# A change to a kernel

A Trainium2 kernel in raw Bass. Each change is traced through the code before it is run; then its result is given, and at the end why.

## The inputs

From the reference program:

~~~python
D_MODEL = 2048
BATCH = 1
SEQ = 256
DEPTH = 1
GRID_W = 64
CTX_LEN = 256
EPS = 1e-6
RWKV_HEADS = 16
RWKV_HEAD = 64
RWKV_DIM = RWKV_HEADS * RWKV_HEAD
DECAY_LORA = 96
AAA_LORA = 96
GATE_LORA = 256
N_DIR = 2
DECAY_SCALE = math.exp(-0.5)
LNX_EPS = 64e-5
MLA_HEADS = 16
Q_LORA = 512
KV_LORA = 512
QK_NOPE = 128
QK_ROPE = 64
V_HEAD = 128
ROPE_THETA = 10000.0
ATTN_SCALE = (QK_NOPE + QK_ROPE) ** -0.5
Q_BLOCK = 128
D_FF = 5632
CONV_W = 3
N_BRANCH = 2
RWKV_IN = 3 * RWKV_DIM + N_DIR * DECAY_LORA + N_DIR * AAA_LORA + GATE_LORA
MLA_IN = Q_LORA + KV_LORA + QK_ROPE
GATE_IN = N_BRANCH * D_MODEL
D_IN = RWKV_IN + MLA_IN + GATE_IN
RWKV_SPLITS = [RWKV_DIM, 2 * RWKV_DIM, 3 * RWKV_DIM,
               3 * RWKV_DIM + N_DIR * DECAY_LORA,
               3 * RWKV_DIM + N_DIR * (DECAY_LORA + AAA_LORA)]
DEPTH_2 = 2
D_MIX = D_MODEL
SSD_WIDTH = D_MIX // 2
SSD_HEAD_DIM = 64
SSD_HEADS = SSD_WIDTH // SSD_HEAD_DIM
SSD_GROUPS = 2
SSD_STATE = 128
SSD_CONV = 4
def setup_inputs(seed=0):
    out = dict(first_inputs(seed))
    for name, value in second_inputs(seed + 1).items():
        if name != "x":
            out[name + "_2"] = value
    return out
def setup_inputs(seed=0):
    import zlib
    import numpy as np
    out = dict(_drawn_inputs(seed))
    spreads = {}
    factors = {'norm_mix_pre': 4.386,
     'norm_mix_post': 7.419,
     'norm_ffn_pre': 6.316,
     'norm_ffn_post': 8.0,
     'rwkv_k_k': 6.653,
     'rwkv_k_a': 5.606,
     'rwkv_lnx_w': 8.0,
     'rwkv_lnx_b': 7.663,
     'mla_q_norm': 8.0,
     'mla_kv_norm': 8.0,
     'gate_b': 8.0,
     'ffn_conv_b': 8.0,
     'norm_w_2': 3.899,
     'ssd_conv_b_2': 4.838,
     'ssd_norm_w_2': 6.78,
     'cfm_conv_b_2': 8.0,
     'cfm_ln_w_2': 8.0,
     'cfm_ln_b_2': 8.0,
     'att_q_norm_w_2': 8.0,
     'att_k_norm_w_2': 8.0,
     'att_lambda_q1_2': 8.0,
     'att_lambda_k1_2': 8.0,
     'att_lambda_q2_2': 5.026,
     'att_lambda_k2_2': 3.764,
     'att_subln_w_2': 8.0,
     'ssd_d_2': 64.0}
    for name, (base, spread) in spreads.items():
        noise = np.random.default_rng([zlib.crc32(name.encode()), seed]).standard_normal(out[name].shape)
        drawn = base * np.exp(spread * noise) if base else spread * noise
        out[name] = __import__('jax').numpy.asarray(drawn.astype(out[name].dtype))
    for name, factor in factors.items():
        out[name] = (out[name] * factor).astype(out[name].dtype)
    return out
~~~

## The kernel

This version passes the check below. Parts that the changes do not touch are left out, as marked.

~~~python
import math
from contextlib import ExitStack, contextmanager
import numpy as np
import concourse.bass as bass
from concourse import mybir
F32 = mybir.dt.float32
ACT = mybir.ActivationFunctionType
ALU = mybir.AluOpType
AX = mybir.AxisListType.X
P = 128
T = 256
D = 2048
DC = D // P
EPS = 1e-6
R_DIM, R_HEADS, R_HEAD = 1024, 16, 64
RC = R_DIM // P
# ... lines 17 to 20 left out
ATTN_SCALE = (NOPE + ROPE) ** -0.5
FF = 5632
FB = FF // 512
FC = FF // P
DEPTH_2 = 2
S_HEADS, S_STATE = 16, 128
CFM_K = 31
A_HEADS = 4
SLOTS = 4
GATE_EARLY = 28
WK = 4
TILE = WK * 512
def _tiles(w):
    k, n = w.shape
    kp, npad = -(-k // 512) * 512, -(-n // 512) * 512
    if (kp, npad) != (k, n):
        wp = np.zeros((kp, npad), np.float32)
        wp[:k, :n] = w
        w = wp
    t = w.reshape(kp // 512, WK, P, npad // 512, 512).transpose(3, 0, 2, 1, 4)
    return t.reshape(-1, P, TILE)
def _columns(v):
    v = np.asarray(v)
    return v.reshape(-1, P).T
def _pack_weights(a):
# ... lines 46 to 51 left out
    for j in range(4):
        out += [_tiles(ada[:, D + 512 * j:D + 512 * (j + 1)]), _tiles(ada[:, 512 * j:512 * (j + 1)])]
    kv = lambda n: _tiles(w[:, R_DIM + 512 * n:R_DIM + 512 * (n + 1)])
    out += [kv(2), kv(1), _tiles(w[:, 0:R_DIM // 2]), kv(3), _tiles(w[:, o:o + 4 * DLORA])]
    out += [_tiles(w[:, r_in + Q_LORA:r_in + Q_LORA + KV_LORA]), _tiles(w[:, r_in:r_in + Q_LORA]), _tiles(w[:, R_DIM // 2:R_DIM])]
    uq = a['mla_w_uq'][0].reshape(Q_LORA, M_HEADS, NOPE + ROPE)
    ukv = a['mla_w_ukv'][0].reshape(KV_LORA, M_HEADS, NOPE + VH)
    for g in range(M_HEADS // 4):
        h = slice(4 * g, 4 * g + 4)
# ... lines 61 to 68 stand in the diff
        xbc, s = 1024, 1024 + 1536
        z, x, bc = w[:, :xbc], w[:, xbc:xbc + 1024], w[:, xbc + 1024:s]
# ... lines 71 to 76 stand in the diff
def _pack_gates(a):
    m_in = a['w_in'][0].shape[1] - 2 * D
    w = a['w_in'][0][0:D // 2, m_in:m_in + GATE_EARLY * P]
    return w.reshape(2, WK, P, GATE_EARLY, P).transpose(3, 0, 2, 1, 4).reshape(2 * GATE_EARLY, P, WK * P)
def _pack_front(a):
    o = 3 * R_DIM
    w = a['w_in'][0]
    r_in = o + 4 * DLORA + GLORA
    m_in = r_in + Q_LORA + KV_LORA + ROPE
    kpe = w[:, m_in - ROPE:m_in]
    first = _tiles(w[:, R_DIM:R_DIM + 512])
    second = _tiles(np.concatenate([w[:, o + 4 * DLORA:r_in], kpe, kpe], 1))
    return np.stack([first, second], 1).reshape(8, P, TILE)
POOL_CHUNKS = (0,)
ARENA = 43480
COLS = [('w0', 2 * RC), ('a0', 2 * RC), ('k_k', RC), ('k_a', RC), ('r_k', RC), ('lnx_w', RC), ('lnx_b', RC),
        ('mu_r', RC), ('mu_kv', 2 * RC), ('mu_wa', 4), ('mu_g', 2), ('b_ada', 96),
# ... lines 94 to 106 left out
def _pack_columns(a):
    pad = lambda v: np.concatenate([v, np.zeros((v.shape[0], P - v.shape[1]), np.float32)], 1).reshape(-1)
# ... lines 109 to 111 left out
    parts = {
        'w0': a['rwkv_w0'][0], 'a0': a['rwkv_a0'][0], 'k_k': a['rwkv_k_k'][0], 'k_a': a['rwkv_k_a'][0],
        'r_k': a['rwkv_r_k'][0], 'lnx_w': a['rwkv_lnx_w'][0], 'lnx_b': a['rwkv_lnx_b'][0],
        'mu_r': mu[:R_DIM], 'mu_kv': mu[R_DIM:o], 'mu_wa': pad(mu[o:o + 4 * DLORA].reshape(4, DLORA)),
# ... lines 116 to 119 left out
    return np.concatenate([_columns(np.asarray(parts[n]).reshape(-1)) for n, _ in COLS], 1)
# ... lines 121 to 184 left out
class Line:
    def __init__(self, sem):
        self.sem, self.count, self.turn = sem, {}, {}
    def _value(self, key):
        n = self.count.get(key, 0)
        if key in self.turn:
            i, per = self.turn[key]
            return i * per + n
        return n
    def up(self, eng, by=1):
        key = ('inc', id(eng))
        self.count[key] = self.count.get(key, 0) + by
        return by
    def now(self, eng):
        return self._value(('inc', id(eng)))
    def due(self, eng, by=1):
        key = ('wait', id(eng))
        self.count[key] = self.count.get(key, 0) + by
        return self._value(key)
@contextmanager
def turns(eng, n, per):
    with eng.Fori(0, n) as i:
        before = {}
        for line, k in per.items():
            for role in ('inc', 'wait'):
                key = (role, id(eng))
                before[line, key] = line.count.get(key, 0)
                line.turn[key] = (i, k)
        yield i
        for (line, key), was in before.items():
            moved = line.count.get(key, 0) - was
            assert moved in (0, per[line]), (line.sem, key, moved, per[line])
            if moved:
                line.count[key] = was + moved * n
            del line.turn[key]
def build_program(nc, A, out):
    ctx = ExitStack()
    with ctx:
        ring = ctx.enter_context(nc.sbuf_tensor("ring", [P, SLOTS, WK, 512], F32))
# ... lines 224 to 227 left out
        adac = ctx.enter_context(nc.sbuf_tensor("adac", [P, 96, 2], F32))
        small = ctx.enter_context(nc.sbuf_tensor("small", [P, 64], F32))
        arena = ctx.enter_context(nc.sbuf_tensor("arena", [P, ARENA], F32))
        ps = ctx.enter_context(nc.psum_tensor("ps", [P, 8, 512], F32))
        A = {**A, **{k: nc.dram_tensor(k, [P, DC * T], F32, kind="Internal").ap() for k in ("keep_h", "keep_o")},
# ... lines 233 to 235 left out
        V, S, G, M = nc.vector, nc.scalar, nc.gpsimd, nc.tensor
        def line(name):
            return Line(ctx.enter_context(nc.semaphore(name)))
        def view(off, *dims):
            n = int(np.prod(dims))
            assert off + n <= ARENA, (off, dims)
            v = arena[:, off:off + n]
            if len(dims) == 1:
                return v
            names = "abcde"[:len(dims)]
            return v.rearrange(f"p ({' '.join(names)}) -> p {' '.join(names)}",
                               **{x: d for x, d in zip(names, dims)})
# ... lines 248 to 255 left out
        def K(name, i=0, n=1):
            at = COL[name][0]
            return col[:, at + i:at + i + n]
        def spread(c, *shape):
            return c.unsqueeze(len(c.shape)).to_broadcast([P, *shape])
        def over(m, n, *shape):
            return m.unsqueeze(1).to_broadcast([P, n, *shape])
        dve_step, act_step, pool_step = line("dve_step"), line("act_step"), line("pool_step")
        stage_end = line("stage_end")
        stages = [0]
        filled = [line(f"slot_filled_{s}") for s in range(SLOTS)]
        slot_left = line("tile_left")
        tile_at = [0]
# ... lines 269 to 298 left out
        def per_tiles(n):
            assert n % SLOTS == 0
            return {slot_left: n, **{f: 16 * n // SLOTS for f in filled}}
        def take_tile(pe):
            s = tile_at[0] % SLOTS
            tile_at[0] += 1
            pe.wait_ge(filled[s].sem, filled[s].due(pe, 16))
            return s
        def took(pe, n, k):
            tile_at[0] += n * (k - 1)
        class Banks:
# ... lines 310 to 312 left out
            def per(self, k=1):
                return {x: k for x in self.full + self.free}
        def column_block(pe, b, half, ktiles, moving, subs=((0, 128), (128, 128), (256, 128), (384, 128)), extra=None,
# ... lines 316 to 319 left out
            for kt in range(ktiles):
                if kt < len(before):
                    before[kt]()
                slot = take_tile(pe)
# ... lines 324 to 346 left out
        def rms(X, chunks, width, feats, sq, rstd, bank=0):
            step = max(1, chunks // 4)
# ... lines 349 to 375 left out
        rr = view(16384, RC, T)
# ... lines 377 to 394 left out
        def load_small(a):
            first = 2 * P + 2
# ... lines 397 to 415 left out
        def front_pe(p):
            p.wait_ge(c_ready.sem, 1)
            def ada_tile(g, kt):
                slot = take_tile(p)
# ... lines 420 to 508 left out
        def front_dve(v):
# ... lines 510 to 518 left out
            def step(ins):
                ins.then_inc(dve_step.sem, dve_step.up(v))
                v.wait_ge(dve_step.sem, dve_step.now(v))
# ... lines 522 to 544 left out
            def columns(g, at):
                v.wait_ge(col_mm.sem, g + 1)
                bias = K('b_ada', at, 4).unsqueeze(2).to_broadcast([P, 4, 2])
# ... lines 548 to 576 left out
        def shift(eng, step, X, parts, segs, mu, tmp):
            E = eng
            X, tmp = X[0:parts], tmp[0:parts]
# ... lines 580 to 611 left out
        def late_sums(v, first, last):
            for n in range(first, last):
                s, b, kt = n % LATE_SLOTS, n // 4, n % 4
                v.wait_ge(late_in[s].sem, late_in[s].due(v, 16))
                for k in range(WK):
# ... lines 617 to 619 left out
                    else:
                        v.wait_ge(late_summed.sem, late_summed.now(v))
                        ins = V.scalar_tensor_tensor(part[:, b], late[:, s, k], c, part[:, b], ALU.mult, ALU.add)
# ... lines 623 to 784 left out
        def mla_pe(p):
            slot_of = {}
            def unit(g, u):
# ... lines 788 to 792 left out
                bank = unit_bank(u)
# ... lines 794 to 799 left out
                first = u in ("qr", "qn0", "kn0", "v0")
                if first:
                    slot_of[u[0:2]] = take_tile(p)
                slot = slot_of[u[0] + u[1]] if u[0] != "v" else slot_of["v0"]
# ... lines 804 to 855 left out
            def values(g, h):
                n, bank = 4 * g + h, out_bank(g, h)
# ... lines 858 to 899 left out
        def mla_act(a):
# ... lines 901 to 904 left out
            def exps(g, h):
                b0 = score_banks(g, h)
                a.wait_ge(s_max.sem, 4 * g + h + 1)
                for qt in range(2):
                    ins = S.activation(pr[:, h % 2, qt], ps[:, b0 + qt, :], ACT.Exp,
                                       bias=mx[:, h % 2, 2 + qt:3 + qt], scale=ATTN_SCALE,
# ... lines 911 to 936 left out
        def mla_dve(v):
            def unit_move(g, u):
                b, bank = g % 2, unit_bank(u)
# ... lines 940 to 1015 left out
        HF = 4
        JOBS = 8
        y_acc, k_acc = view(0, RC, T), view(2048, RC, T)
        upw = view(4096, 2, 2, R_DIM)
        RB = 20992
# ... lines 1021 to 1053 left out
        ev = {n: x.sem for n, x in L.items()}
        up_in, rw_zero, ring_free, v_kept = line("up_in"), line("rw_zero"), line("ring_free"), line("v_kept")
        STEPS, LATER = ("z5", "x5", "x5", "z6"), ("fin", "fin", "u", "u")
        GATE_GROUPS = [(0, 4, ("own",) * 4, "own"), (0, 5, ("own",) * 4, "own")]
# ... lines 1058 to 1099 left out
        def rw_sp(sp, first_tiles):
            scr, scr_y, scr_t = A['pack'], A['pack_y'], A['pack_t']
            def load_gates(i):
                for k in range(4):
                    if i > 0:
                        sp.wait_ge(piece_mm.sem, 4 * i - 3 + k)
                    src, dst = A['gates'][4 * i + k], gate_slot(i, k)
                    if len(dst.shape) == 4:
                        src, dst = src.rearrange("p (a c) -> p a c", a=2), dst.rearrange("p a b c -> p a (b c)")
                    else:
                        dst = dst.rearrange("p k n -> p (k n)")
# ... lines 1111 to 1115 left out
            def gates_before(n):
# ... lines 1117 to 1125 left out
                first = gates_by(n, "own") + gates_by(n, "fin") if n > 0 else gates_by(0, "own")[1:]
# ... lines 1127 to 1176 left out
        def rw_pe(p):
            vtok = lambda n, x, h: kv[:, RC + n % 2 * HF + h % 4,
                                      n // 4 * T + x * P + h // 4 * 64:n // 4 * T + x * P + h // 4 * 64 + 64]
            def values():
                p.wait_ge(rw_zero.sem, 3)
                for g in range(8):
                    bank = 1 + g % 7
# ... lines 1184 to 1307 left out
            def gate_pieces(n, spot):
                for i in gates_of(n):
                    bank, spots = GATE_GROUPS[i][1:3]
# ... lines 1311 to 1455 left out
            for n in range(JOBS):
                more = n + 1 < JOBS
# ... lines 1458 to 1492 left out
        def rw_act(a):
# ... lines 1494 to 1506 left out
            def decays(n):
# ... lines 1508 to 1510 left out
                for x in range(2):
                    t = slice(x * P, (x + 1) * P)
                    first, last = (0, P) if direction(n, x) == 0 else (P, 0)
# ... lines 1514 to 1521 left out
            def key_rates(n):
                s, hf, q, i, b = job(n)
                a.wait_ge(ev['a_in'], n + 1)
                for c in range(HF):
                    f = hf * HF + c
                    ins = S.activation(KT[:, b, c], BT[:, b, c], ACT.Identity, scale=K('k_a', f),
                                       bias=one_less[:, f:f + 1])
# ... lines 1529 to 1596 left out
            for n in range(JOBS):
                more = n + 1 < JOBS
# ... lines 1599 to 1634 left out
        def rw_dve(v):
            def step(ins):
                ins.then_inc(dve_step.sem, dve_step.up(v))
                v.wait_ge(dve_step.sem, dve_step.now(v))
# ... lines 1639 to 1650 left out
            def own_keys(q, b0):
                v.wait_ge(ev['kkb_mm'], q + 1)
                for c in range(RC):
                    ins = V.scalar_tensor_tensor(kk_of[q][:, c], kv[:, c, q * T:(q + 1) * T], K('k_k', c),
# ... lines 1655 to 1690 left out
                v.sem_inc(ev['kt_ready'], 1)
# ... lines 1692 to 1718 left out
            def substitute(n, rows):
# ... lines 1720 to 1722 left out
                for j in rows:
# ... lines 1724 to 1729 left out
                    ins = V.tensor_tensor(pk[:, 0:j, j + 1:32], pk[:, 0:j, j + 1:32], t, ALU.add)
# ... lines 1731 to 1747 left out
                    V.tensor_tensor(st, st, spread(fr[:, b, x], HF, 64), ALU.mult).then_inc(ev['s_in'], 1)
                v.wait_ge(ev['s_in'], 2 * n + 2)
            def outputs(n):
                s, hf, q, i, b = job(n)
                y = [y_acc[:, hf * HF:hf * HF + HF, x * P:(x + 1) * P] for x in range(2)]
                bank = lambda k: ps[:, k, :].rearrange("p (c t) -> p c t", c=HF)
                for x in range(2 if i == 1 else 0):
                    v.wait_ge(ev['sr_mm'], 2 * (n - 4) + x + 1)
                    V.tensor_tensor(y[x], y[x], bank(4 + x), ALU.add).then_inc(ev['sr_in'], 1)
                for x in range(2):
                    v.wait_ge(ev['sr_in'], 2 * (n - 4) + 2)
                    v.wait_ge(ev['y_mm'], 2 * (n - 4) + x + 1)
                    V.tensor_tensor(y[x], y[x], bank(2 + x), ALU.add).then_inc(ev['y_in'], 1)
# ... lines 1761 to 1770 left out
            for n in range(JOBS):
                more = n + 1 < JOBS
# ... lines 1773 to 1789 left out
        po = {n: after_front(f"post_{n}") for n in (
# ... lines 1791 to 1795 left out
        bon = view(10240, RC, T)
# ... lines 1797 to 1806 left out
        def merge_pe(p):
# ... lines 1808 to 1815 left out
            def bonuses():
                p.wait_ge(hx_late_in.sem, 16)
                p.wait_ge(po['centred'].sem, 1)
                p.wait_ge(po['bonus'].sem, 1)
                by_head(bon, po['bonus_mm'])
            def variances():
                p.wait_ge(po['squares'].sem, 1)
                p.wait_ge(po['bonus_in'].sem, 1)
# ... lines 1824 to 1826 left out
                mm.then_inc(po['var_mm'].sem, 1)
            def roots():
                p.wait_ge(po['inv_in'].sem, 1)
                for c in range(RC):
                    mm = M.matmul(ps[:, c // 2, c % 2 * T:(c % 2 + 1) * T], headT[:, c], rs16, start=True, stop=True)
                mm.then_inc(po['rs_mm'].sem, 1)
            def gate_products():
                p.wait_ge(po['gls'].sem, 1)
                p.wait_ge(g2_in.sem, 16)
                p.wait_ge(po['scaled'].sem, 1)
# ... lines 1837 to 1840 left out
                mm.then_inc(po['gate_mm'].sem, 1)
            p.wait_ge(ev['sr_in'], 8)
            p.sem_inc(bm.free[1].sem, bm.free[1].up(p))
            column_block(p, bm, 1, 4, lambda kc: gate_h_late[:, kc] if kc < RC else hx_late[:, kc - RC],
# ... lines 1845 to 1853 left out
            p.wait_ge(po['yr_in'].sem, 1)
# ... lines 1855 to 1859 left out
        def merge_act(a):
            def sigmoids(b, src):
                for c in range(4):
                    ins = S.activation(gp[:, 4 * b + c], src(c), ACT.Sigmoid, bias=K('gate_b', 4 * b + c))
                ins.then_inc(gate_in.sem, 1)
            S.activation(gl[:], gl[:], ACT.Sigmoid).then_inc(po['gls'].sem, 1)
            a.wait_ge(ev['y_mm'], 8)
            a.dma_start(vx, A['keep_v'].rearrange("p (c t) -> p c t", c=RC)).then_inc(vx_in.sem, 16)
# ... lines 1868 to 1871 left out
            a.wait_ge(po['centred'].sem, 1)
            S.activation(ysq[:], yc[:], ACT.Square).then_inc(po['squares'].sem, 1)
            a.wait_ge(po['bonus_in'].sem, 1)
            for c in range(RC):
                ins = S.activation(bon[:, c], bon[:, c], ACT.Identity, bias=K('lnx_b', c))
            ins.then_inc(po['biased'].sem, 1)
            a.wait_ge(po['var_in'].sem, 1)
            S.activation(rs16, rs16, ACT.Sqrt).then_inc(po['root'].sem, 1)
            a.wait_ge(bm.full[1].sem, 1)
            sigmoids(EARLY_BLOCKS, lambda c: ps[:, 4 + c, 0:T])
            a.wait_ge(gate_in.sem, 1)
            a.sem_inc(bm.free[1].sem, bm.free[1].up(a))
            a.wait_ge(po['rs_mm'].sem, 1)
            a.dma_start(gp[:, 16:GATE_EARLY].rearrange("p c t -> p (c t)"), A['keep_g'][:, 16 * T:GATE_EARLY * T])\
                .then_inc(parts_in[1].sem, 16)
            for b in range(EARLY_BLOCKS):
                a.wait_ge(gate_sum.sem, b + 1)
# ... lines 1889 to 1899 stand in the diff
                full[h] += 1
                v.wait_ge(bm.full[h].sem, full[h])
                return ps[:, 4 * h:4 * h + 4, 0:T]
            def gates(b):
                h = GATE_HALF[b]
                kept = gp[:, 4 * b:4 * b + 4]
                v.wait_ge(parts_in[b // 4].sem, 16)
# ... lines 1907 to 1912 stand in the diff
            v.wait_ge(vx_in.sem, 16)
            V.scalar_tensor_tensor(as4(bon), all4(0), 0.5, as4(vx), ALU.mult, ALU.mult).then_inc(po['bonus_in'].sem, 1)
            v.wait_ge(po['var_mm'].sem, 1)
            V.tensor_scalar(rs16, ps[64:80, 0, 0:T], 1.0 / R_HEAD, LNX_EPS, ALU.mult, ALU.add).then_inc(po['var_in'].sem, 1)
            v.wait_ge(po['root'].sem, 1)
            V.reciprocal(rs16, rs16).then_inc(po['inv_in'].sem, 1)
            v.wait_ge(po['rs_mm'].sem, 1)
            v.wait_ge(po['centred'].sem, 1)
            for c in range(RC):
                ins = V.scalar_tensor_tensor(yc[:, c], ps[:, c // 2, c % 2 * T:(c % 2 + 1) * T], K('lnx_w', c), yc[:, c],
                                             ALU.mult, ALU.mult)
            ins.then_inc(po['scaled'].sem, 1)
            v.wait_ge(po['scaled'].sem, 1)
            v.wait_ge(po['biased'].sem, 1)
            V.tensor_tensor(yc[:], yc[:], bon[:], ALU.add).then_inc(dve_step.sem, dve_step.up(v))
            v.wait_ge(dve_step.sem, dve_step.now(v))
            gates(0)
            v.wait_ge(po['gate_mm'].sem, 1)
            V.tensor_tensor(as4(yR), as4(yc), all4(0), ALU.mult).then_inc(po['yr_in'].sem, 1)
            v.wait_ge(po['yr_in'].sem, 1)
# ... lines 1933 to 1949 left out
        def again(name):
            return Line(spent_left.pop())
# ... lines 1952 to 1956 left out
        def pairs(p, n, ktiles, moving, banks=None):
            banks = banks or win
            with turns(p, n, {**per_tiles(2 * ktiles), **banks.per()}):
                for h in range(2):
                    column_block(p, banks, h, ktiles, moving)
            took(p, 2 * ktiles, n)
        xT, oM, hs = view(0, DC, T), view(4096, DC, T), view(16384, DC, T + 1)
        oS, rsx, rs2 = view(8192, DC, T), view(12288, T), view(12800, T)
# ... lines 1965 to 1970 left out
        bw, bf = Banks("out", again), Banks("ffn", again)
        def wait(eng, name, n=1):
            eng.wait_ge(nb[name].sem, nb[name].due(eng, n))
        def root_table(a):
            S.activation(warm, K('gate_b', 0, 2), ACT.Square).then_inc(act_step.sem, act_step.up(a))
            a.wait_ge(act_step.sem, act_step.now(a))
            S.activation(warm, warm, ACT.Sqrt).then_inc(act_step.sem, act_step.up(a))
        def out_pe(p, ktiles, moving, before, second=None, squares=4):
# ... lines 1979 to 1982 left out
            wait(p, "acc")
            for c in range(4):
                M.matmul(ps[:, 0, 0:T], C('ones'), sq4[:, 0, c], start=(c == 0), stop=False)
            wait(p, "sq", squares)
# ... lines 1987 to 1990 left out
        def out_act(a):
            for b in range(4):
                a.wait_ge(bw.full[b % 2].sem, bw.full[b % 2].due(a))
# ... lines 1994 to 1997 left out
            wait(a, "var")
            S.activation(rsx, rsx, ACT.Sqrt).then_inc(nb["root"].sem, nb["root"].up(a))
        def out_dve(v, into):
            for b in range(4):
                h = b % 2
                v.wait_ge(bw.full[h].sem, bw.full[h].due(v))
                wait(v, "sq")
# ... lines 2005 to 2015 left out
        def variance(v, r, src):
            wait(v, "sum")
            V.tensor_scalar(r, src, 1.0 / D, EPS, ALU.mult, ALU.add).then_inc(nb["var"].sem, nb["var"].up(v))
            v.wait_ge(nb["var"].sem, nb["var"].now(v))
            wait(v, "root")
            V.reciprocal(r, r).then_inc(dve_step.sem, dve_step.up(v))
            v.wait_ge(dve_step.sem, dve_step.now(v))
        def add_to_x(v):
            for g in range(4):
                o, x = oM[:, 4 * g:4 * g + 4], xT[:, 4 * g:4 * g + 4]
                V.tensor_tensor(o, o, over(rsx, 4, T), ALU.mult).then_inc(dve_step.sem, dve_step.up(v))
                v.wait_ge(dve_step.sem, dve_step.now(v))
                V.tensor_tensor(x, x, o, ALU.add).then_inc(nb["x_new"].sem, nb["x_new"].up(v))
        def x_squares(a):
            for g in range(4):
                wait(a, "x_new")
# ... lines 2032 to 2036 left out
        def wout_act(a):
            a.wait_ge(cleared.sem, 1)
            a.dma_start(view(0, DC * T), A['x']).then_inc(x_back.sem, x_back.up(a, 16))
            wait(a, "coefs")
            a.wait_ge(x_back.sem, x_back.due(a, 16))
            for k in range(DC):
                ins = S.activation(hs[:, k, 0:T], xT[:, k], ACT.Copy, scale=cx2[:, k:k + 1])
            ins.then_inc(nb["xs"].sem, nb["xs"].up(a))
            out_act(a)
        def wout_dve(v):
# ... lines 2047 to 2049 left out
            V.tensor_tensor(cg, adac[:, 32:48, 1], K('mix_post', 0, DC), ALU.mult).then_inc(dve_step.sem, dve_step.up(v))
            V.tensor_tensor(cd, adac[:, 80:96, 1], K('ffn_post', 0, DC), ALU.mult).then_inc(dve_step.sem, dve_step.up(v))
            V.scalar_tensor_tensor(cx2, adac[:, 64:80, 1], 1.0, K('ffn_pre', 0, DC), ALU.add, ALU.mult)\
                .then_inc(dve_step.sem, dve_step.up(v))
            V.tensor_copy(hs[:, :, T:T + 1], adac[:, 48:64, 1:2]).then_inc(dve_step.sem, dve_step.up(v))
# ... lines 2055 to 2058 left out
            out_dve(v, ((oM, cg), (oS, cgx)))
            v.wait_ge(x_back.sem, x_back.due(v, 16))
            wait(v, "xs")
            for g in range(4):
                o, x = oS[:, 4 * g:4 * g + 4], hs[:, 4 * g:4 * g + 4, 0:T]
                V.tensor_tensor(o, o, over(rsx, 4, T), ALU.mult).then_inc(dve_step.sem, dve_step.up(v))
                v.wait_ge(dve_step.sem, dve_step.now(v))
                V.tensor_tensor(x, x, o, ALU.add).then_inc(nb["h2"].sem, nb["h2"].up(v))
        gv = view(RB, FC, T)
# ... lines 2068 to 2073 stand in the diff
            wait(p, "ff_acc")
            p.wait_ge(bf.free[1].sem, 1)
            for c in range(4):
# ... lines 2077 to 2083 stand in the diff
                   + [lambda: p.wait_ge(gv_in.sem, gv_in.due(p))],
                   second=lambda: p.wait_ge(bf.free[1].sem, bf.free[1].due(p)), squares=8)
        def ffn_act(a):
# ... lines 2087 to 2098 stand in the diff
                for h in range(2):
                    v.sem_inc(b.free[h].sem, b.free[h].up(v))
            add_to_x(v)
            for b in range(4):
                wait(v, "sq")
                if b:
                    V.tensor_tensor(sq4[:, 0], sq4[:, 0], sq4[:, b], ALU.add).then_inc(dve_step.sem, dve_step.up(v))
# ... lines 2106 to 2139 stand in the diff
            at = COL2[name][0]
            return col2[:, l, at + i:at + i + n]
        hB, yv = view(4096, DC, T), view(4096, DC, T)
        pj = view(8192, 48, T)
        qk = pj[:, 20:28]
        xc = view(20480, 12, T)
        cu, cc = view(23552, 4, T), view(24576, 4, T)
        vT = view(25600, 2, 512)
        xdt = view(26624, 2, S_HEADS, 64)
        zdt, adt, dtv, av, acs = (view(28672 + 32 * n, 2, S_HEADS) for n in range(5))
# ... lines 2150 to 2161 left out
        N = {n: again(f"b2_{n}") for n in (
            "dt_mm z_in expd lnd dt_in a_in acs_mm acs_in v_mm v_in xs_mm xdt_in cb_mm cb_in "
            "conv silu glu_s glu taps taps_pool ea "
            "bc_mm diff dec dmul y_mm y_out out_mm out_in").split()}
        def norm2_pe(p, l):
            groups = range(4) if l == 0 else (0, 3)
            for g in groups:
                if l == 0:
                    wait(p, "sq")
                elif g == 0:
                    wait(p, "acc")
                else:
                    wait(p, "sq", 4)
# ... lines 2175 to 2177 left out
        def norm2_act(a, l):
            x_squares(a)
            wait(a, "var")
            S.activation(rsx, rsx, ACT.Sqrt).then_inc(nb["root"].sem, nb["root"].up(a))
            for g in range(4):
                wait(a, "scaled")
# ... lines 2184 to 2186 left out
        def norm2_dve(v, l):
            if l == 0:
                wait(v, "sq", 4)
# ... lines 2190 to 2200 left out
        def mix_pe(p, l):
# ... lines 2202 to 2215 left out
            def mean():
                p.wait_ge(N['taps'].sem, N['taps'].due(p))
# ... lines 2218 to 2222 left out
            def chunkwise(bank, matrix, src, ready):
                p.wait_ge(ready.sem, ready.due(p))
                for c in range(4):
                    M.matmul(second(bank + c), C(matrix), src[:, c], start=True, stop=True)
            column_block(p, mb, 0, 4, lambda kc: hB[:, kc, :], before=[lambda: wait(p, "hb")] * 4)
# ... lines 2228 to 2263 left out
        def mix_act(a, l):
# ... lines 2265 to 2267 left out
            def drain_block(half, dst, extra=()):
                a.wait_ge(mb.full[half].sem, mb.full[half].due(a))
                for func, to, src in extra:
                    S.activation(to, src, func).then_inc(act_step.sem, act_step.up(a))
                S.copy(dst, ps[:, 4 * half:4 * half + 4, 0:T]).then_inc(act_step.sem, act_step.up(a))
                a.wait_ge(act_step.sem, act_step.now(a))
                a.sem_inc(mb.free[half].sem, mb.free[half].up(a))
# ... lines 2275 to 2351 left out
        def mix_dve(v, l):
# ... lines 2353 to 2357 left out
            bias = over(K2(l, 'dt_b', 0, 16), 2, S_HEADS)
# ... lines 2359 to 2376 left out
            v.sem_inc(N['taps'].sem, N['taps'].up(v))
            for n, c in enumerate(XORD):
# ... lines 2379 to 2381 left out
                src, dst = pj[:, 8 + n], xc[:, c]
# ... lines 2383 to 2385 left out
                for j in range(1, 4):
                    ins = V.scalar_tensor_tensor(dst[:, j:T], src[:, 0:T - j], K2(l, 's_conv_w', 12 * (3 - j) + c),
                                                 dst[:, j:T], ALU.mult, ALU.add)
                    ready = N['conv'] if j == 3 else dve_step
# ... lines 2390 to 2560 left out
        def att_act(a):
            def exps(h):
                a.wait_ge(at['s_max'].sem, at['s_max'].due(a))
                b = h % 2
                for c in range(2):
                    for qt, (lo, hi) in enumerate(((0, P), (P, P + T))):
                        n = 2 * c + qt
                        ins = S.activation(sa[:, b, c, lo:hi], sa[:, b, c, lo:hi], ACT.Exp,
                                           bias=small[:, 16 * b + 4 + n:16 * b + 5 + n], scale=1.0 / 8,
                                           accum_out=small[:, 16 * b + 8 + n:16 * b + 9 + n])
                ins.then_inc(at['s_exp'].sem, at['s_exp'].up(a))
            def turn(h):
                a.wait_ge(at['t_mm'].sem, at['t_mm'].due(a))
                S.copy(wT[:, h % 2], ps[:, 4 + h % 2, 0:384]).then_inc(at['t_in'].sem, at['t_in'].up(a))
# ... lines 2575 to 2585 left out
        def att_dve(v, l):
# ... lines 2587 to 2611 left out
            def mix(h):
# ... lines 2613 to 2620 left out
                for qt, (lo, hi) in enumerate(((0, P), (P, P + T))):
# ... lines 2622 to 2625 left out
                    ins = V.scalar_tensor_tensor(wt[:, b, lo:hi], sa[:, b, 0, lo:hi], r[:, qt:qt + 1],
                                                 sa[:, b, 1, lo:hi], ALU.mult, ALU.subtract)
                    ready = at['w_in'] if qt else dve_step
                    ins.then_inc(ready.sem, ready.up(v))
                    v.wait_ge(ready.sem, ready.now(v))
# ... lines 2631 to 2667 left out
        def out2_dve(v, l):
            for b in range(4):
                h = b % 2
                v.wait_ge(bo.full[h].sem, bo.full[h].due(v))
# ... lines 2672 to 2675 left out
                if l == 0:
                    wait(v, "sq") if b < 3 else None
# ... lines 2678 to 2682 left out
            if l == 0:
                wait(v, "sq")
        stored = again("stored")
        def store_act(a):
            for b in range(4):
                wait(a, "x_new")
# ... lines 2689 to 2696 left out
        def _(pe):
# ... lines 2698 to 2701 left out
            assert tile_at[0] == BEFORE_RWKV
# ... lines 2703 to 2740 left out
                norm2_dve(dve, l)
                mix_dve(dve, l)
                ssd_dve(dve, l)
                att_dve(dve, l)
                out2_dve(dve, l)
        @block.gpsimd
        def _(pool):
            win_pool(pool)
            clear(pool, front_spent)
# ... lines 2750 to 2756 stand in the diff
def _inputs(a):
    a = {k: np.asarray(v) for k, v in a.items()}
    fm = lambda x: x.reshape(T, DC, P).transpose(2, 1, 0).reshape(P, DC * T)
    up = lambda w, w0: np.concatenate([w.transpose(1, 0, 2).reshape(DLORA, 2 * R_DIM), w0.reshape(1, 2 * R_DIM), np.zeros((15, 2 * R_DIM), np.float32)], 0)
    head_rows = (2 * np.arange(8)[None, :, None] + np.arange(P)[None, None, :] // 64 == np.arange(16)[:, None, None])
    return {
        'weights': _pack_weights(a), 'constants': _constants(), 'columns': _pack_columns(a),
        'columns_2': np.stack([_pack_columns_2(a, l) for l in range(DEPTH_2)], 1),
        'dt_w': np.stack([a['w_in_2'][l][:, 2560:2576].reshape(DC, P, S_HEADS).transpose(1, 0, 2)
                          for l in range(DEPTH_2)], 1),
        'x': fm(a['x'][0]), 'ctx': fm(a['ctx'][0]),
        'c': np.stack([a['c_ctx'].reshape(DC, P).T, a['c'][0].reshape(DC, P).T], 2).reshape(P, 2 * DC),
        'front': _pack_front(a),
        'gates': _pack_gates(a),
        'ada_late': _tiles(a['w_ada'][0][:, 2 * D:]),
        'lora_up': np.concatenate([up(a['rwkv_w2'][0], a['rwkv_w0'][0]), up(a['rwkv_a2'][0], a['rwkv_a0'][0])], 1),
        'head_rows': head_rows.astype(np.float32).reshape(16, 8 * P),
        'gate_up': a['rwkv_g2'][0].reshape(2, P, R_DIM).transpose(1, 0, 2).reshape(P, 2 * R_DIM),
    }
def kernel(**inputs):
# ... lines 2777 to 2784 left out
    y = r.results[0]["out_x"].reshape(P, DC, T)
    return np.ascontiguousarray(y.transpose(2, 1, 0)).reshape(1, T, D)
~~~

## The check

Each version is built for the chip and then run in the instruction-level simulator with its race detector on. The run must end, and the outputs must be finite and agree with the reference within bounds. A version can fail by a data race, a semaphore race, a deadlock, NaN or inf, wrong values, a read of memory that it has not written, or a refusal by the build. The simulator fills memory that was never written with NaN and refuses most reads of bytes that still belong to an earlier tile.

## Change 1, to the kernel above

~~~diff
--- before.py
+++ after.py
@@ -61,8 +61,10 @@
         out += [_tiles(x.reshape(512, -1)) for x in
                 (uq[:, h, NOPE:], uq[:, h, :NOPE], ukv[:, h, :NOPE], ukv[:, h, NOPE:])]
     out += [_gate_tiles(w[:, m_in:]), _tiles(a['w_mla_proj'][0]), _tiles(a['w_rwkv_proj'][0]), _tiles(a['w_out'][0])]
-    gate, val = _tiles(a['ffn_w_gate'][0]), _tiles(a['ffn_w_val'][0])
-    out += [np.stack([gate.reshape(FB, 4, P, TILE), val.reshape(FB, 4, P, TILE)], 1).reshape(-1, P, TILE)]
+    gate, val = a['ffn_w_gate'][0], a['ffn_w_val'][0]
+    out += [_tiles(gate[:, 0:512]), _tiles(val[:, 0:512])]
+    gate, val = _chunk_tiles(gate[:, 512:]), _chunk_tiles(val[:, 512:])
+    out += [np.stack([gate.reshape(FB - 1, 4, P, TILE), val.reshape(FB - 1, 4, P, TILE)], 1).reshape(-1, P, TILE)]
     out += [_tiles(a['ffn_w_down'][0])]
     for l in range(DEPTH_2):
         w = a['w_in_2'][l]
@@ -71,6 +73,8 @@
         ca, cg, cz, q, k, v, az = (w[:, s + S_HEADS + 512 * n:s + S_HEADS + 512 * (n + 1)] for n in range(7))
         out += [_tiles(np.concatenate([ca, cg, bc, x, k, q, v, z, cz, az], 1)), _tiles(a['w_out_2'][l])]
     return np.concatenate(out, 0)
+def _chunk_tiles(w):
+    return w.reshape(DC, P, -1, P).transpose(2, 1, 0, 3).reshape(-1, P, TILE)
 def _gate_tiles(w):
     t = _tiles(w).reshape(2 * D // 512, D // 512, P, TILE)
     return np.concatenate([t[GATE_EARLY // 4:].reshape(-1, P, TILE), t[0:GATE_EARLY // 4, 2:4].reshape(-1, P, TILE)], 0)
@@ -1889,11 +1893,6 @@
                 sigmoids(b, lambda c: gp[:, 4 * b + c])
             a.wait_ge(po['yr_in'].sem, 1)
             a.sem_inc(left.sem, 1)
-        def merge_pool(g):
-            g.wait_ge(ev['kt_ready'], JOBS)
-            G.tensor_tensor(bon[:], rr[:], k_acc[:], ALU.mult).then_inc(pool_step.sem, pool_step.up(g))
-            g.wait_ge(pool_step.sem, pool_step.now(g))
-            G.tensor_tensor(bon[:], bon[:], spread(K('r_k', 0, RC), RC, T), ALU.mult).then_inc(po['bonus'].sem, 1)
         def merge_dve(v):
             full = [0, 1]
             def block(h):
@@ -1907,6 +1906,9 @@
                 V.tensor_tensor(kept, block(h), kept, ALU.add).then_inc(gate_sum.sem, 1)
                 v.wait_ge(gate_sum.sem, b + 1)
                 v.sem_inc(bm.free[h].sem, bm.free[h].up(v))
+            V.tensor_tensor(bon[:], rr[:], k_acc[:], ALU.mult).then_inc(dve_step.sem, dve_step.up(v))
+            v.wait_ge(dve_step.sem, dve_step.now(v))
+            V.tensor_tensor(bon[:], bon[:], spread(K('r_k', 0, RC), RC, T), ALU.mult).then_inc(po['bonus'].sem, 1)
             v.wait_ge(po['mean_mm'].sem, 1)
             V.scalar_tensor_tensor(as4(yc), all4(0), -1.0 / R_HEAD, as4(y_acc), ALU.mult, ALU.add).then_inc(po['centred'].sem, 1)
             v.wait_ge(po['bonus_mm'].sem, 1)
@@ -2068,6 +2070,38 @@
         F0 = RB + FC * T
         u, cv, ct, ge = (view(F0 + 1024 * n, 4, T) for n in range(4))
         conv_ready, gelu_ready, gv_in = again("ff_conv"), again("ff_gelu"), again("gv_in")
+        HD = DC // 2
+        h2 = view(8192, DC, T)
+        T1, T2, T3, T4 = view(13312, HD, P), view(14336, HD, P), view(15360, HD, P), view(40448, HD, P)
+        S_SET = [view(4096, 4, HD, P), view(36352, 4, HD, P)]
+        p1 = view(13056, 2, P)
+        h2_scaled, h2_in, t_in4 = again("h2_scaled"), again("h2_in"), again("t_in4")
+        s_in, p1_in = again("s_in"), again("p1_in")
+        PAIRS = 4
+        ff_first = [0]
+        def quadrants(slot):
+            w = ring[:, slot].rearrange("p k (a n) -> p (k a) n", n=P)
+            return w[:, 0:HD], w[:, HD:DC]
+        def pair_pe(p, half):
+            p.wait_ge(bf.free[half].sem, bf.free[half].due(p))
+            X, Y = ps[:, 4 * half], ps[:, 4 * half + 1]
+            S1, S2, S3, S4 = (S_SET[half][:, n] for n in range(4))
+            def product(o, w, x):
+                for k in range(HD):
+                    mm = M.matmul(o, w[:, k], x(k), start=(k == 0), stop=(k == HD - 1))
+                    if k == 0:
+                        first = mm
+                return first, mm
+            A11, A12 = quadrants(take_tile(p))
+            product(X[:, 0:P], A11, lambda k: h2[:, k, 0:P])[0].then_inc(slot_left.sem, slot_left.up(p))
+            product(X[:, P:2 * P], A12, lambda k: h2[:, HD + k, 0:P])
+            A21, A22 = quadrants(take_tile(p))
+            product(Y[:, 3 * P:4 * P], A22, lambda k: T4[:, k])
+            p.wait_ge(s_in.sem, s_in.due(p))
+            product(Y[:, 0:P], S1, lambda k: T1[:, k])[0].then_inc(slot_left.sem, slot_left.up(p))
+            product(Y[:, P:2 * P], S3, lambda k: T3[:, k])
+            product(X[:, 2 * P:3 * P], S2, lambda k: T2[:, k])
+            product(X[:, 3 * P:4 * P], S4, lambda k: h2[:, HD + k, P:T])[1].then_inc(bf.full[half].sem, bf.full[half].up(p))
         def ffn_pe(p):
             moving = lambda kc: hs[:, kc, :]
             column_block(p, bf, 0, 4, moving, before=[lambda: wait(p, "h2")] * 4)
@@ -2077,7 +2111,13 @@
                 mm = M.matmul(ps[:, 7, 0:T], C('ones'), sq4[:, 0, c], start=(c == 0), stop=(c == 3))
             mm.then_inc(nb["sum"].sem, nb["sum"].up(p))
             column_block(p, bf, 1, 4, moving, last_bank=lambda: wait(p, "var", 2))
-            pairs(p, FB - 1, 4, moving, bf)
+            p.wait_ge(t_in4.sem, 1)
+            ff_first[0] = tile_at[0] % SLOTS
+            ff_first[1:] = [f.count['wait', id(p)] for f in filled]
+            with turns(p, FB - 1, {**per_tiles(2 * PAIRS), **bf.per(2), s_in: PAIRS}):
+                for j in range(PAIRS):
+                    pair_pe(p, j % 2)
+            took(p, 2 * PAIRS, FB - 1)
             p.wait_ge(bf.free[0].sem, bf.free[0].due(p))
             out_pe(p, FB, lambda kc: gv[:, kc, :],
                    [lambda: p.wait_ge(gv_in.sem, gv_in.due(p, FB - 1))] + [lambda: None] * (FB - 2)
@@ -2087,12 +2127,29 @@
             x_squares(a)
             wait(a, "var")
             S.activation(rs2, rs2, ACT.Sqrt).then_inc(nb["root"].sem, nb["root"].up(a))
-            with turns(a, FB, {conv_ready: 1, gelu_ready: 1}) as i:
+            def gelus(i):
                 a.wait_ge(conv_ready.sem, conv_ready.due(a))
                 for s in range(4):
                     ins = S.activation(ge[:, s], cv[:, s], ACT.Gelu_apprx_tanh,
                                        bias=K('conv_b', 0, FC)[:, bass.ds(i * 4 + s, 1)])
                 ins.then_inc(gelu_ready.sem, gelu_ready.up(a))
+            def first_product(half):
+                a.wait_ge(bf.full[half].sem, bf.full[half].due(a))
+                S.copy(p1[:, half], ps[:, 4 * half, 0:P]).then_inc(p1_in.sem, p1_in.up(a))
+            for c in range(DC):
+                if c % 4 == 0:
+                    a.wait_ge(h2_scaled.sem, c // 4 + 1)
+                ins = S.activation(h2[:, c], h2[:, c], ACT.Identity, bias=adac[:, 48 + c, 1:2])
+            ins.then_inc(h2_in.sem, 1)
+            gelus(0)
+            for h in range(2):
+                bf.full[h].due(a)
+            with turns(a, FB - 1, {conv_ready: 1, gelu_ready: 1, p1_in: PAIRS, bf.full[0]: 2, bf.full[1]: 2}) as i:
+                first_product(0)
+                first_product(1)
+                gelus(i + 1)
+                first_product(0)
+                first_product(1)
             out_act(a)
         def ffn_dve(v):
             for b in (bf, bw):
@@ -2106,34 +2163,77 @@
                     v.wait_ge(dve_step.sem, dve_step.now(v))
             v.sem_inc(nb["ff_acc"].sem, nb["ff_acc"].up(v))
             variance(v, rs2, ps[:, 7, 0:T])
-            with turns(v, FB, {**bf.per(), conv_ready: 1, gelu_ready: 1, gv_in: 1, dve_step: 6}) as i:
+            def step(ins, ready=dve_step):
+                ins.then_inc(ready.sem, ready.up(v))
+                v.wait_ge(ready.sem, ready.now(v))
+            def taps(i):
                 tap = lambda j: K('conv_w', j * FC, FC)[:, bass.ds(i * 4, 4)].unsqueeze(2).to_broadcast([P, 4, T])
-                shift_of = lambda b: ps[:, b:b + 4, T:T + 1].to_broadcast([P, 4, T])
-                v.wait_ge(bf.full[0].sem, bf.full[0].due(v))
-                V.tensor_tensor(u[:], ps[:, 0:4, 0:T], over(rs2, 4, T), ALU.mult).then_inc(dve_step.sem, dve_step.up(v))
+                V.tensor_tensor(cv[:], u[:], tap(1), ALU.mult).then_inc(dve_step.sem, dve_step.up(v))
+                step(V.tensor_tensor(ct[:], u[:], tap(0), ALU.mult))
+                step(V.tensor_tensor(cv[:, :, 1:T], cv[:, :, 1:T], ct[:, :, 0:T - 1], ALU.add))
+                step(V.tensor_tensor(ct[:], u[:], tap(2), ALU.mult))
+                step(V.tensor_tensor(cv[:, :, 0:T - 1], cv[:, :, 0:T - 1], ct[:, :, 1:T], ALU.add), conv_ready)
+            def gated(i):
+                v.wait_ge(gelu_ready.sem, gelu_ready.due(v))
+                step(V.tensor_tensor(gv[:, bass.ds(i * 4, 4), :], ge[:], ct[:], ALU.mult), gv_in)
+            def whole(dst, half):
+                shift = ps[:, 4 * half:4 * half + 4, T:T + 1].to_broadcast([P, 4, T])
+                v.wait_ge(bf.full[half].sem, bf.full[half].due(v))
+                step(V.tensor_tensor(dst[:], ps[:, 4 * half:4 * half + 4, 0:T], over(rs2, 4, T), ALU.mult))
+                step(V.tensor_tensor(dst[:], dst[:], shift, ALU.add), bf.free[half])
+            def weight_sums(half):
+                a, b = ((ff_first[0] + 2 * half + n) % SLOTS for n in range(2))
+                for slot in (a, b):
+                    v.wait_ge(filled[slot].sem, filled[slot].due(v, 16))
+                (A11, A12), (A21, A22) = quadrants(a), quadrants(b)
+                S1, S2, S3, S4 = (S_SET[half][:, n] for n in range(4))
+                V.tensor_tensor(S1, A21, A22, ALU.add).then_inc(dve_step.sem, dve_step.up(v))
+                step(V.tensor_tensor(S3, A11, A21, ALU.subtract))
+                step(V.tensor_tensor(S2, S1, A11, ALU.subtract))
+                V.tensor_tensor(S4, A12, S2, ALU.subtract).then_inc(s_in.sem, s_in.up(v))
+            def quarters(dst, n, half):
+                q = dst.rearrange("p c (h t) -> p (c h) t", h=2)[:, 4 * n:4 * n + 4]
+                two = lambda x: x.unsqueeze(1).to_broadcast([P, 2, P])
+                bank = lambda k: ps[:, 4 * half + k, 0:4 * P].rearrange("p (n t) -> p n t", n=4)
+                v.wait_ge(p1_in.sem, p1_in.due(v))
+                step(V.tensor_tensor(q[:, 0:4:3], two(p1[:, half]), bank(0)[:, 1:3], ALU.add))
+                step(V.tensor_tensor(q[:, 1:3], two(q[:, 3]), bank(1)[:, 0:2], ALU.add))
+                V.tensor_tensor(q[:, 3], q[:, 2], bank(1)[:, 0], ALU.add).then_inc(dve_step.sem, dve_step.up(v))
                 v.wait_ge(dve_step.sem, dve_step.now(v))
-                V.tensor_tensor(u[:], u[:], shift_of(0), ALU.add).then_inc(bf.free[0].sem, bf.free[0].up(v))
-                v.wait_ge(bf.free[0].sem, bf.free[0].now(v))
-                V.tensor_tensor(cv[:], u[:], tap(1), ALU.mult).then_inc(dve_step.sem, dve_step.up(v))
-                v.wait_ge(dve_step.sem, dve_step.now(v))
-                V.tensor_tensor(ct[:], u[:], tap(0), ALU.mult).then_inc(dve_step.sem, dve_step.up(v))
-                v.wait_ge(dve_step.sem, dve_step.now(v))
-                V.tensor_tensor(cv[:, :, 1:T], cv[:, :, 1:T], ct[:, :, 0:T - 1], ALU.add)\
-                    .then_inc(dve_step.sem, dve_step.up(v))
-                v.wait_ge(dve_step.sem, dve_step.now(v))
-                V.tensor_tensor(ct[:], u[:], tap(2), ALU.mult).then_inc(dve_step.sem, dve_step.up(v))
-                v.wait_ge(dve_step.sem, dve_step.now(v))
-                V.tensor_tensor(cv[:, :, 0:T - 1], cv[:, :, 0:T - 1], ct[:, :, 1:T], ALU.add)\
-                    .then_inc(conv_ready.sem, conv_ready.up(v))
-                v.wait_ge(conv_ready.sem, conv_ready.now(v))
-                v.wait_ge(bf.full[1].sem, bf.full[1].due(v))
-                V.tensor_tensor(ct[:], ps[:, 4:8, 0:T], over(rs2, 4, T), ALU.mult).then_inc(dve_step.sem, dve_step.up(v))
-                v.wait_ge(dve_step.sem, dve_step.now(v))
-                V.tensor_tensor(ct[:], ct[:], shift_of(4), ALU.add).then_inc(bf.free[1].sem, bf.free[1].up(v))
-                v.wait_ge(bf.free[1].sem, bf.free[1].now(v))
-                v.wait_ge(gelu_ready.sem, gelu_ready.due(v))
-                V.tensor_tensor(gv[:, bass.ds(i * 4, 4), :], ge[:], ct[:], ALU.mult).then_inc(gv_in.sem, gv_in.up(v))
-                v.wait_ge(gv_in.sem, gv_in.now(v))
+                step(V.tensor_tensor(q[:, 1:3], q[:, 1:3], ps[:, 4 * half:4 * half + 2, 3 * P:4 * P], ALU.add), bf.free[half])
+            for f, n in zip(filled, ff_first[1:]):
+                f.due(v, n)
+            for g in range(4):
+                V.tensor_tensor(h2[:, 4 * g:4 * g + 4], hs[:, 4 * g:4 * g + 4, 0:T], over(rs2, 4, T), ALU.mult)\
+                    .then_inc(h2_scaled.sem, h2_scaled.up(v))
+            whole(u, 0)
+            taps(0)
+            v.wait_ge(h2_in.sem, 1)
+            B11, B12, B21, B22 = (h2[:, HD * k:HD * k + HD, P * t:P * t + P] for k in range(2) for t in range(2))
+            V.tensor_tensor(T1, B12, B11, ALU.subtract).then_inc(dve_step.sem, dve_step.up(v))
+            step(V.tensor_tensor(T3, B22, B12, ALU.subtract))
+            step(V.tensor_tensor(T2, B22, T1, ALU.subtract))
+            V.tensor_tensor(T4, B21, T2, ALU.subtract).then_inc(t_in4.sem, 1)
+            weight_sums(0)
+            whole(ct, 1)
+            gated(0)
+            def turn(i, more):
+                weight_sums(1)
+                quarters(u, 0, 0)
+                weight_sums(0)
+                quarters(u, 1, 1)
+                taps(i)
+                weight_sums(1)
+                quarters(ct, 0, 0)
+                if more:
+                    weight_sums(0)
+                quarters(ct, 1, 1)
+                gated(i)
+            with turns(v, FB - 2, {bf.free[0]: 2, bf.free[1]: 2, conv_ready: 1, gelu_ready: 1, gv_in: 1, s_in: PAIRS,
+                                   p1_in: PAIRS, dve_step: PAIRS * 3 + PAIRS * 3 + 4,
+                                   **{f: 16 * 2 * PAIRS // SLOTS for f in filled}}) as i:
+                turn(i + 1, True)
+            turn(FB - 1, False)
             out_dve(v, ((oM, cd),))
             add_to_x(v)
         def K2(l, name, i=0, n=1):
@@ -2750,7 +2850,6 @@
             end_stage(pool)
             end_stage(pool)
             rw_pool(pool)
-            merge_pool(pool)
             clear_pool(pool)
             for l in range(DEPTH_2):
                 mix_pool(pool, l)
~~~

### Trace

1. Hunks in order.
   - Weight packing: the first 512 gate and value columns keep `_tiles`; the other 5120 go through the new `_chunk_tiles`.
   - `merge_pool` goes. Its two `bon` products move to `merge_dve`, on `dve_step` and `po['bonus']`.
   - New views `h2`, T1 to T4, `S_SET`, `p1`; semaphores `h2_scaled`, `h2_in`, `t_in4`, `s_in`, `p1_in`; new `pair_pe`.
   - `ffn_pe`: `pairs` becomes a loop of four `pair_pe` calls.
   - `ffn_act`: adds the h2 bias, `gelus` and `first_product`.
   - `ffn_dve`: rewritten around `weight_sums` and `quarters`.
   - The pool program drops its call.

2. Tile count and order. `_chunk_tiles` reshapes [2048, 5120] to (16,128,40,128) and transposes to (40,128,16,128). That is 40 tiles of [128, 2048], each holding one 128-column output chunk over all of K. The stack gives 4 gate chunks, then 4 value chunks, per group. The total is 8 + 80 = 88 tiles, as before. `quadrants` views a slot as [P,16,128]: the first 8 planes are lower K, the last 8 upper K. Pairs 0 and 1 are gate, 2 and 3 value, matching `quarters(u, …)` then `quarters(ct, …)`.

3. Is the algebra right? The sums are S1=A21+A22, S3=A11−A21, S2=S1−A11, S4=A12−S2, T1=B12−B11, T3=B22−B12, T2=B22−T1, T4=B21−T2. Bank X holds A11·B11, A12·B21, S2·T2, S4·B22. Bank Y holds S1·T1, S3·T3, nothing, A22·T4.
   - `q[:, 0:4:3]` sets q0 = P1+A12·B21 = C11, and q3 = P1+S2T2.
   - `q[:, 1:3]` sets q1 = q3+S1T1 and q2 = q3+S3T3. Then q3 = q2+S1T1 = C22.
   - The final add puts S4B22 on q1, giving C12, and A22T4 on q2. The sign of T4 is flipped from the textbook and the add replaces a subtract, so q2 = C21.
   
   All four quarters are right. h2 = hs·rs2 plus `adac[:, 48 + c, 1:2]` equals the old scale followed by the column-T shift.

4. PSUM accumulation. Several groups share a bank with `start=(k == 0)`. The Trainium skill's PSUM page says `first_mm` clears bits, not data, over the bank. Each group finishes before the next starts, so finished columns keep their data. Each DVE instruction has one PSUM input, because P1 is copied to SBUF `p1` by ACT.

5. Space. The ranges are S_SET[0] 4096–8192, h2 8192–12288, rsx 12288–12544, rs2 12800–13056, p1 13056–13312, T1–T3 13312–16384, hs 16384–20496, gv 20992–32256, u/cv/ct/ge 32256–36352, S_SET[1] 36352–40448, T4 40448–41472. ARENA is 43480 and the new views are disjoint from each other. S_SET[0] is `oM`: `add_to_x` on the same DVE reads it earlier, and `out_dve` rewrites it only after `bw.full`, behind every pair on PE. h2 is old `oS`, last read by DVE. Where `sq4`, `cd` and the like sit is left out.

6. Counts per DVE turn. `weight_sums` raises `dve_step` 3 times, four calls: 12. `quarters` 3 each: 12. `taps` 4. Sum 28 = `PAIRS * 3 + PAIRS * 3 + 4`. Each half's `bf.free` rises 2; `conv_ready`, `gv_in` and the gelu wait are 1; `s_in` and `p1_in` are 4. PE takes 8 tiles, 32 per `filled`, and raises `slot_left` 8. ACT does two `first_product` per half. All asserts hold. `conv_ready` totals 1+9+1 = 11 = FB, matched by `gelus(0)` plus ten.

7. DVE waits on `filled`. PE is traced first, so `ff_first` holds its slot and counts; `f.due(v, n)` seeds DVE. The prologue takes half 0, 9 turns take 4 pairs, the last takes 3: 1+36+3 = 40 pairs. In turn i slot 2 first waits n+32i+32 and slot 0 first waits n+32i+16, which match pairs 4i+2 and 4i+1.

8. Can the ring be refilled under a reader? `slot_left` is raised by the first matmul of P1 and by the first of S1·T1. The second comes after all A reads on PE and after the `s_in` wait that covers DVE's reads. The first fires with tile a still in use. This is sound if a count says the tile before is left, and unsound if it frees the tile just begun. `column_block` and the loader are left out. `product` returns its first matmul expressly for this, which agrees with the former reading; no printed line shows the latter.

9. Deadlock under that reading. DVE `weight_sums(1)` of the first turn needs tiles 2 and 3; their slots are both free by pair 0's first matmul, which needs `free[0]` from `whole(u, 0)` and `t_in4`, both already done. `weight_sums(0)` for pair 2 needs tile 1 left, at pair 1's first matmul, which needs `free[1]` from `whole(ct, 1)`. `weight_sums(1)` for pair 3 needs pair 2 begun, after `quarters(u, 0, 0)`. `weight_sums(0)` for the next turn needs pair 3 begun, after `quarters(u, 1, 1)`. ACT's `gelus(i + 1)` waits for `taps(i)`, which needs only the first two `first_product` results. No cycle. The last turn's `more` False skips a sum for which there is no tile.

10. Overwrites. The second `weight_sums(0)` follows `quarters(u, 0, 0)`, whose `p1_in` wait stands behind `bf.full[0]`, raised by the pair's last matmul. Likewise half 1. `p1[:, half]` is rewritten only after the next `bf.full`, which follows `bf.free`, raised by the last quarter add. `cv` is rewritten after `gated` waited for the gelu; `ge` only after the next `conv_ready`. DVE and ACT reads of bank 4·half are separated by `p1_in`.

11. `bf.full` is now waited by ACT, with value 1 skipped by hand; PE's pair 0 makes 2. No second increment can pass a wait, since `free` follows `p1_in`. `bf.free[0]` totals 1+1+20 = 22; PE waits 1, then 2 to 21, then 22.

12. h2 hand-off. DVE raises `h2_scaled` per 4 chunks, ACT adds the bias in place and raises `h2_in` on the last, and DVE waits before T1. T1 and T3 are both settled by the `step` on T3; T2 by its own; T4 raises `t_in4`, which PE awaits. PE's h2 reads inherit ACT's writes through it. That hand-off is whole.

13. The moved bonus. The pool had waited on `kt_ready`, raised by DVE itself; DVE now reads `rr` and `k_acc` later in its own program and waits between its two products. PE still waits on `po['bonus']`, and `mean_mm` is awaited after, so nothing waits back on DVE's first ops. `bon` is written later than before. Writers in the omitted parts of `rw_pool` are not visible.

14. Weighing. No printed line yields a fault. Unseen points are the `slot_left` convention, five more semaphores popped by `again`, and the other tenants of 36352–41472 and 13056–16384. The riskiest new access is DVE's read of ring slots; `p.wait_ge(s_in.sem, s_in.due(p))` ahead of the second `slot_left` closes it. The forecast is that the version passes.

Verdict before the run: it passes the check (chance of passing: 77 in 100).

### Result

The version passed the check.

## Why change 1 passed

A near version failed with a data race:

~~~text
RaceCondition: Single-core race (core 0)
READ(ring) without proper synchronization with prior op WRITE(ring) that updates slot_filled_1 to 640, but this READ only waited on slot_filled_1 >= 624. The prior op is SDMA packets on HWDGE queue of SP (qSPDynamicHW) engines 0,1,2,3,4,5,6,7,8,9,10,11,12,13,14,15 (#431 on engine 0).
Prior Instruction I-579 :  SP DMACopy out=[dt.float32@ring_set+2048:[[8192, 128], [1, 2048]], R64[SP_bcreg0_lo:SP_bcreg0_hi]] in=[dt.float32@in_weights_set:R[SP_tmp_577][[2048, 128], [1, 2048]], R64[SP_bcreg0_lo:SP_bcreg0_hi]] queue=qSPDynamicHW mode=Copy oob_is_err=True cce_op=AluOpType.bypass single_packet=False ant_dge_precooked=True  update:S[slot_filled_1]+=16
[cut]
~~~

From that version to this one:

~~~diff
--- before.py
+++ after.py
@@ -2114,6 +2114,5 @@
             p.wait_ge(t_in4.sem, 1)
             ff_first[0] = tile_at[0] % SLOTS
-            for f in filled:
-                f.count['wait', id(V)] = f.count['wait', id(p)]
+            ff_first[1:] = [f.count['wait', id(p)] for f in filled]
             with turns(p, FB - 1, {**per_tiles(2 * PAIRS), **bf.per(2), s_in: PAIRS}):
                 for j in range(PAIRS):
@@ -2186,5 +2185,5 @@
                 a, b = ((ff_first[0] + 2 * half + n) % SLOTS for n in range(2))
                 for slot in (a, b):
-                    v.wait_ge(filled[slot].sem, filled[slot].due(V, 16))
+                    v.wait_ge(filled[slot].sem, filled[slot].due(v, 16))
                 (A11, A12), (A21, A22) = quadrants(a), quadrants(b)
                 S1, S2, S3, S4 = (S_SET[half][:, n] for n in range(4))
@@ -2203,4 +2202,6 @@
                 v.wait_ge(dve_step.sem, dve_step.now(v))
                 step(V.tensor_tensor(q[:, 1:3], q[:, 1:3], ps[:, 4 * half:4 * half + 2, 3 * P:4 * P], ALU.add), bf.free[half])
+            for f, n in zip(filled, ff_first[1:]):
+                f.due(v, n)
             for g in range(4):
                 V.tensor_tensor(h2[:, 4 * g:4 * g + 4], hs[:, 4 * g:4 * g + 4, 0:T], over(rs2, 4, T), ALU.mult)\
@@ -2230,5 +2231,6 @@
                 gated(i)
             with turns(v, FB - 2, {bf.free[0]: 2, bf.free[1]: 2, conv_ready: 1, gelu_ready: 1, gv_in: 1, s_in: PAIRS,
-                                   p1_in: PAIRS, dve_step: PAIRS * 3 + PAIRS * 3 + 4}) as i:
+                                   p1_in: PAIRS, dve_step: PAIRS * 3 + PAIRS * 3 + 4,
+                                   **{f: 16 * 2 * PAIRS // SLOTS for f in filled}}) as i:
                 turn(i + 1, True)
             turn(FB - 1, False)
~~~

The new cross-engine read is the easiest place to break. In `weight_sums`, DVE reads ring slots that SP's DMA fills, so its `filled` wait must grow on every trip. `turns` makes a value trip-dependent only for lines in its dictionary, keyed by `id(eng)`.

The passing version lists `**{f: 16 * 2 * PAIRS // SLOTS for f in filled}`, which is 32 per slot and trip. It calls `filled[slot].due(v, 16)` under the loop's own engine, and seeds that key with `f.due(v, n)` from PE's counts. A slot that waits for n+32 on the first trip then waits for n+64 on the second.

The near version counted under `id(V)` and left `filled` out of the dictionary. Its waits therefore stayed at the first trip's values. The message fits: the READ of `ring` waited for `slot_filled_1 >= 624`, while the DMA it needed raises it to 640, one fill of 16 later. The printed part of the message does not name the reading instruction. The repair changes only the fill waits of `weight_sums`, and the fixed values are right on the first trip, so the read is one of `weight_sums` after that trip.

The deciding rule comes from the code (`Line._value` and `turns`) and the message. The Trainium skill's DMA page agrees that only the full increment means the data has landed.

The trace in hindsight. Step 7 decided it: `f.due(v, n)` seeds DVE, and the waits n+32i+32 and n+32i+16 match pairs 4i+2 and 4i+1; 1+36+3 = 40 pairs recounts. 

Step 14 names the ring read as riskiest but quotes the `s_in` wait, which guards refilling; the near failure is the other direction, closed in step 7.

Step 8 rested on the unprinted `column_block` and loader, step 5 on unprinted placements, step 13 on unprinted `rw_pool`. In this simulator run the pass settles the `slot_left` convention, the semaphore supply and the arena tenants.

To carry over. When a second engine starts reading DMA-filled ring slots inside a counted hardware loop, check that its fill wait is seeded from the earlier count, listed in that loop's per-trip dictionary, and counted under the same engine object the loop uses.
